# A change to a kernel

A Trainium2 kernel in raw Bass. Each change is traced through the code before it is run; then its result is given, and at the end why.

## The inputs

From the reference program:

~~~python
D_MODEL = 1024
BATCH = 1
SEQ = 256
DEPTH = 2
GRID_W = 64
CTX_LEN = 256
NORM_EPS = 1e-6
MLA_HEADS = 8
MLA_Q_RANK = 256
MLA_KV_RANK = 128
MLA_NOPE = 64
MLA_ROPE = 32
MLA_V = 64
MLA_WIDTH = MLA_HEADS * MLA_V
ROPE_BASE = 10000.0
Q_BLOCK = 128
POOL_WINDOWS = (2, 4, 8, 16)
POOL_WIDTH = 512
POOL_GROUP = POOL_WIDTH // len(POOL_WINDOWS)
GLA_HEADS = 4
GLA_DK = 64
GLA_DV = 128
GLA_KW = GLA_HEADS * GLA_DK
GLA_WIDTH = GLA_HEADS * GLA_DV
GLA_GATE_RANK = 16
GLA_TAU = 16.0
GLA_CHUNK = 64
N_BRANCH = 3
IN_NAMES = ('mla_q', 'mla_kv', 'mla_kr', 'mla_gate', 'pool_x', 'pool_gate',
            'gla_q', 'gla_k', 'gla_v', 'gla_af', 'gla_ab', 'gla_gate', 'merge')
IN_SIZES = (MLA_Q_RANK, MLA_KV_RANK, MLA_ROPE, MLA_WIDTH, POOL_WIDTH, POOL_WIDTH,
            GLA_KW, GLA_KW, GLA_WIDTH, GLA_GATE_RANK, GLA_GATE_RANK, GLA_WIDTH, N_BRANCH * D_MODEL)
D_IN = sum(IN_SIZES)
CHUNK = 64
N_LEFT_CHUNKS = 8
BAND = (N_LEFT_CHUNKS + 1) * CHUNK
HEAD_DIM = 64
def setup_inputs(seed=0):
    out = dict(first_inputs(seed))
    for name, value in second_inputs(seed + 1).items():
        if name != "x":
            out[name + "_2"] = value
    return out
def setup_inputs(seed=0):
    import zlib
    import numpy as np
    out = dict(_drawn_inputs(seed))
    spreads = {}
    factors = {'mla_q_norm': 8.0,
     'mla_kv_norm': 3.703,
     'gla_af_b': 3.636,
     'gla_ab_b': 3.651,
     'rg_b_a_2': 54.526,
     'rg_b_i_2': 27.386}
    for name, (base, spread) in spreads.items():
        noise = np.random.default_rng([zlib.crc32(name.encode()), seed]).standard_normal(out[name].shape)
        drawn = base * np.exp(spread * noise) if base else spread * noise
        out[name] = jnp.asarray(drawn.astype(out[name].dtype))
    for name, factor in factors.items():
        out[name] = (out[name] * factor).astype(out[name].dtype)
    return out
~~~

## The kernel

This version passes the check below. Parts that the changes do not touch are left out, as marked.

~~~python
import itertools
import math
import concourse.bass as bass
from concourse import mybir
from contextlib import ExitStack
P = 128
D = 1024
KT = D // P
SEQ, CTX = 256, 256
TOK = CTX + SEQ
DEPTH = 2
QR, KVR = 256, 128
# ... lines 13 to 56 left out
order = ([0, 1, 2, 3], [1, 0, 3, 2])
def mla_units(l):
    return [(h + e, qb, CTX if qb < 2 else TOK) for h in range(0, HEADS, 2) for qb in range(0 if l == 0 else 2, 4) for e in range(2)]
b2_units = [(h, qb, SEQ) for h in range(HEADS) for qb in range(2)]
# ... lines 61 to 71 stand in the diff
def steps_of(l):
    blocks = ([("z", b) for b in range(8, 12)] + [("g", j) for j in range(4, 12)] + [("z", b) for b in range(2, 6)]
              + [("gv", i) for i in range(2)])
# ... lines 75 to 77 left out
    if l == 0:
        for p in range(MOD_START, MOD_FIRST):
            place[mod_step(p) + 2].append(("m", p))
    return place
def stream():
    order, at = [], {}
    def group(name, plan, first, count):
        at[name] = len(order)
        order.extend(range(2 * plan + first, 2 * plan + first + count))
    def mod_pair(p):
        at["m", 0, p] = len(order)
        order.extend(mod_halves(p))
    for p in range(MOD_START):
# ... lines 91 to 129 left out
    return order, at
STREAM, AT = stream()
WHOLE = {AT["m", 0, p] + c for p in range(MOD_ALL) for c in range(2)}
SPLITS = list(itertools.accumulate(int(k not in WHOLE) for k in range(HALVES)))
def ahead(k, count):
    while k < HALVES - 1 and count:
        k += 1
        count -= k not in WHOLE
# ... lines 138 to 144 stand in the diff
        order.append(k)
        for item in held:
            item[1] -= 1
        order += [j for j, left in held if not left]
        held = [item for item in held if item[1]]
    return order
# ... lines 151 to 155 left out
def free_slots(k):
    if k < MOD_START:
        return [0, 1, 2, 3, 5, 13, 14, 15, 16]
    if k < AT["z", 0, FIRST[0]]:
# ... lines 160 to 189 left out
    slot, nth, before, last, uses = [], [], [], {}, {}
# ... lines 191 to 214 left out
def program(nc, x_t, wstream, small, vecs, consts, rel, consts2, out_t):
# ... lines 216 to 222 left out
    with ExitStack() as ctx:
# ... lines 224 to 227 left out
        def sem(name):
            return ctx.enter_context(nc.semaphore(name))
# ... lines 230 to 260 left out
        CV = [sb(f"CV{i}", a, KT, 32) for i, a in enumerate((even(109), even(133), even(138)))]
        MROW = [sb(f"MROW{i}", a, 512) for i, a in enumerate((even(103), even(78)))]
# ... lines 263 to 323 left out
        BANK = [ctx.enter_context(nc.psum_tensor(f"B{i}", [P, 512], f32)) for i in range(8)]
        S = BANK[4:6]
# ... lines 326 to 351 left out
        hi_ready, lo_ready, halves_done = sem("hi_ready"), sem("lo_ready"), sem("halves_done")
# ... lines 353 to 355 left out
        bank_free = [sem(f"bank_free{i}") for i in range(8)]
        dve_step, act_step, pool_step = sem("dve_step"), sem("act_step"), sem("pool_step")
        cv_ready, select_ready, sel_ready, shift_ready = sem("cv_ready"), sem("select_ready"), sem("sel_ready"), sem("shift_ready")
        sq_added = sem("sq_added")
        soft_ready, sq_ready, sq_sum, rstd_ready = sem("soft_ready"), sem("sq_ready"), sem("sq_sum"), sem("rstd_ready")
        xraw_ready, xh_ready, xl_ready = sem("xraw_ready"), sem("xh_ready"), sem("xl_ready")
# ... lines 362 to 397 left out
            def take(self, b):
                self.n[b] += 1
                return self.n[b]
# ... lines 401 to 403 left out
        where, proj_at, second = {}, {}, []
        @block.sync
        def _(sp):
            def half(k):
                if BEFORE[k]:
                    sp.wait_ge(halves_done, BEFORE[k])
# ... lines 410 to 429 left out
        def _(pool):
            n = Count()
            p = nc.gpsimd
            def link(ins):
                ins.then_inc(pool_step, 1)
                pool.wait_ge(pool_step, n.next(pool_step))
# ... lines 436 to 454 left out
            pool.wait_ge(halves_done, AT["z", 0, FIRST[0]])
# ... lines 456 to 475 left out
            pool.wait_ge(halves_done, AT["wout", 1] + 3)
# ... lines 477 to 488 left out
        def _(pe):
# ... lines 490 to 492 left out
            def take(b, *key):
                count = banks.take(b)
                if count > 1:
                    pe.wait_ge(bank_free[b], count - 1)
                if key:
                    where[key] = (b, count)
                return BANK[b]
            def taken_out(*key):
                b, count = where[key]
                pe.wait_ge(bank_free[b], count)
# ... lines 503 to 510 left out
            def some_columns(k0, outs, xh, xl, kts, between=None):
                for i, kt in enumerate(kts):
                    yield kt
                    for h, out in enumerate(outs):
# ... lines 515 to 520 left out
                        if i == KT - 1:
                            last.then_inc(halves_done, 1)
            def mod_pair(p, bank, cv):
                k = AT["m", 0, p]
                for h in range(k, k + 2):
                    pe.wait_ge(raw_in[SLOT[h]], 16 * NTH[h])
                for j in range(2):
                    for c in range(2):
                        at = 32 * (2 * c + j)
                        last = mm(bank[at:at + 32, :], cv[:, 2 * (p % 4) + j, :], raw_of(k + c)[:, j * 512:(j + 1) * 512],
                                  start=p % 4 == 0, stop=p % 4 == 3, tile_position=(0, at))
                last.then_inc(halves_done, 2)
            def mod_turn(bank, rows):
                for m in range(4):
                    last = mm(bank[:, 4 * m:4 * m + 4], rows[:, m * P:(m + 1) * P], SELT[:, :], start=True, stop=True)
                return last
            def residual_sum(l):
                bank = take(5, "rs", l)
                if l == 0:
                    n.next(sq_ready, KT // 2)
# ... lines 541 to 551 stand in the diff
                for m in range(first, KT - 1):
                    pe.wait_ge(msq_ready, n.at(msq_ready) + m + 1)
                    mm(bank[:, 0:w], ones[:, 0:P], sq[:, m, :], start=False, stop=False)
# ... lines 555 to 557 left out
            def column(k, out, xh, xl):
                pe.wait_ge(lo_ready, SPLITS[k])
                last = product3(out, k, [(kt, xh(kt), xl(kt)) for kt in range(KT)])
                last.then_inc(halves_done, 1)
            def last_column(k, out, xh, xl, w, pb, sq, *key, between=lambda: None):
# ... lines 563 to 570 left out
                last.then_inc(halves_done, 1)
                between()
                post_sum_end(sums, w, sq)
            def first_block(l):
# ... lines 575 to 577 left out
                def ring_take(*key):
                    return take(banks.ring(ring), *key)
                def first_turn(s):
# ... lines 581 to 583 left out
                    mod_turn(bank, MROW[0]).then_inc(sel_ready, 1)
# ... lines 585 to 615 left out
                def gv_blocks(i):
                    outs = [ring_take("gv", l, i, 0), ring_take("gv", l, i, 1)]
                    for half in range(2):
                        k = AT["gv", l, i] + half
                        pe.wait_ge(lo_ready, SPLITS[k])
                        for tb in range(4):
                            bank, rows_ = outs[tb // 2][:, tb % 2 * 256:tb % 2 * 256 + 256], slice(tb * P, (tb + 1) * P)
                            for j in range(4):
                                kt, cols = 4 * half + j, slice(j * 256, (j + 1) * 256)
                                for p, (x, wt) in enumerate(((XH[l], hi_of(k)), (XL[l], hi_of(k)), (XH[l], lo_of(k)))):
                                    last = mm(bank, x[:, kt, rows_], wt[:, cols], start=kt == 0 and p == 0 and tb % 2 == 0,
                                              stop=kt == KT - 1 and p == 2, skip_group_check=True)
                        last.then_inc(halves_done, 1)
# ... lines 629 to 631 left out
                def queries(h):
                    projected(product(ring_take("q", l, h)[:, 0:w],
                                      [(SW[:, (HEADS * k + h) * P:(HEADS * k + h + 1) * P], Z[:, Z_QLAT + k, t])
                                       for k in range(2)]), "q", l, h)
                def keys(h):
                    projected(product(ring_take("k", l, h)[:, :], [(SW[:, SW_MORE + SW_UK + h * NOPE:SW_MORE + SW_UK + (h + 2) * NOPE], Z[:, Z_KV, :])]),
# ... lines 638 to 646 stand in the diff
                mm(bank[:, :], ones[:, 0:P], SQ3[:, 0, :], start=True, stop=True).then_inc(lat_sum, 1)
                bank = take(5, "qsum", l)
# ... lines 649 to 656 stand in the diff
                    projected(product(ring_take("v", l, tb)[:, :], [(Z[:, Z_KV, tb * P:(tb + 1) * P], SW[:, SW_MORE + SW_UV:SW_MORE + SW_UV + 512])]), "v", l, tb)
                taken_out("z", l, Z_MISC)
                pe.wait_ge(const_in, 16)
                projected(product(ring_take("kr", l)[KR:KR + ROPE, 0:SEQ], [(rot, Z[KR:KR + ROPE, Z_MISC, XT])]), "kr", l)
# ... lines 661 to 670 left out
                def score(u):
# ... lines 672 to 674 left out
                    taken_out("k", l, h - h % 2)
# ... lines 676 to 678 left out
                def turn(u):
# ... lines 680 to 748 left out
                def branch(b, i):
# ... lines 750 to 755 left out
                    last.then_inc(halves_done, 1)
# ... lines 757 to 826 left out
                outs3 = [ring_take("W", l, i)[:, 0:w] for i in range(3)]
                for kt in some_columns(k0, outs3, xh, xl, range(KT)):
                    pe.wait_ge(xl_ready, n.next(xl_ready))
                pb, sq = (PB0, SQ) if l == 0 else (PB_, SQ2)
                for i in range(3, 7):
                    column(k0 + i, ring_take("W", l, i)[:, 0:w], xh, xl)
# ... lines 833 to 840 stand in the diff
            def nl(kt, h=0):
                return XL2[:, kt, :]
            def old_part(i, kts):
                k = AT[f"gate_up{i}"]
                out = take(5) if 0 in kts else BANK[5]
# ... lines 846 to 853 left out
            def added_part(i):
# ... lines 855 to 860 left out
                last.then_inc(halves_done, 1)
            def pre_normed(k0, ring):
# ... lines 863 to 874 left out
                last.then_inc(halves_done, 1)
            def token_rows(k, half, outs):
# ... lines 877 to 882 left out
                last.then_inc(halves_done, 1)
            def ffn(i):
# ... lines 885 to 892 left out
                for u in range(FB - TAIL):
# ... lines 894 to 900 left out
                    last.then_inc(halves_done, 1)
# ... lines 902 to 904 left out
                for m in range(KT):
# ... lines 906 to 908 left out
                    for u in range(FB - TAIL, FB):
                        for p, (w, h) in enumerate(((hi_of(k0 + u), HH), (hi_of(k0 + u), HL), (lo_of(k0 + u), HH))):
                            last = mm(outs[m][:, 0:SEQ], w[:, m * P:(m + 1) * P], h[:, u, :], start=False, stop=u == FB - 1 and p == 2)
                        if m == KT - 1:
                            last.then_inc(halves_done, 1)
# ... lines 914 to 916 left out
            def attention():
# ... lines 918 to 951 left out
                def turn(g):
# ... lines 953 to 1016 left out
            def recurrence():
# ... lines 1018 to 1023 left out
                def mixed(k, half):
# ... lines 1025 to 1030 left out
                    last.then_inc(halves_done, 1)
# ... lines 1032 to 1057 left out
        def _(act):
# ... lines 1059 to 1064 left out
            def link(ins):
                ins.then_inc(act_step, 1)
                act.wait_ge(act_step, n.next(act_step))
            def hi_upto(k):
                while split[0] <= min(k, HALVES - 1):
                    h = split[0]
                    split[0] += 1
                    if h not in WHOLE:
                        act.wait_ge(raw_in[SLOT[h]], 16 * NTH[h])
                        A(hi_of(h), raw_of(h), ACT.Copy).then_inc(hi_ready, 1)
            def taken_out(*key):
                b, count = where[key]
                act.wait_ge(bank_free[b], count)
            def free(*key):
                return bank_free[where[key][0]]
            def root(key, src, out, scale, ready):
                b, count = where[key]
# ... lines 1082 to 1084 left out
            def bank_of(*key):
                return BANK[where[key][0]]
# ... lines 1087 to 1092 left out
            A(c_rep(CV[0]), c_pairs(), ACT.Copy).then_inc(cv_ready, 1)
            tables(LN_EXP)
            lam = V[:, VEC["lam"]:VEC["lam"] + KT]
# ... lines 1096 to 1101 stand in the diff
            def first_block(l):
                t, w = query_tokens(l), WIDE[l]
                zg, yh, sg, mg = ZG[l], YH[l], SG[l], MG[l]
                lead = (4 if l == 0 else 5) - 2
                if l == 0:
# ... lines 1107 to 1110 left out
                    hi_upto(AT["z", 0, FIRST[1]])
                else:
                    for k in range(0, KT, 2):
# ... lines 1114 to 1119 stand in the diff
                        act.wait_ge(shift_ready, k // 4 + 1)
                    for e, s in enumerate((CT, XT)):
                        act.wait_ge(xraw_ready, n.next(xraw_ready))
                        A(XH[l][:, k, s], XN[:, k, s], ACT.Identity, bias=MOD[:, 3 * KT * l + k, e:e + 1]).then_inc(xh_ready, 1)
                    if l == 0 and k < 2:
                        hi_upto(AT["z", 0, FIRST[2 + k]])
                hi_upto(AT["g", l, 0] + (3 if l == 0 else 1))
                for i, b in enumerate(FIRST):
                    ts = tokens(l, b)
                    src = bank_of("z", l, b)[:, 0:ts.stop - ts.start]
                    act.wait_ge(halves_done, AT["z", l, b] + 1)
                    if b != Z_MISC:
                        A(SQ3[:, max(0, i - 1), 0:ts.stop - ts.start], src, ACT.Square).then_inc(zsq_ready, 1)
                    A(Z[:, b, ts], src, ACT.Copy).then_inc(free("z", l, b), 1)
                hi_upto(AT["g", l, 0] + 1)
                act.wait_ge(lat_sum, 2 * l + 1)
                root(("kvsum", l), bank_of("kvsum", l)[:, :], RA[:, :], 1.0 / KVR, lat_rstd)
                act.wait_ge(lat_sum, 2 * l + 2)
                root(("qsum", l), bank_of("qsum", l)[:, 0:w], RB[:, 0:w], 1.0 / QR, lat_rstd)
                tables(EXP_TANH)
                def gate_block(j):
                    act.wait_ge(halves_done, AT["g", l, j] + 1)
                    A(zg[:, j, :], bank_of("g", l, j)[:, 0:w], ACT.Tanh, scale=0.5).then_inc(gate_t, 1)
# ... lines 1143 to 1146 left out
                if l == 0:
                    A(c_rep(CV[1]), c_pairs(), ACT.Copy).then_inc(cv_ready, 1)
                for tb in range(4):
                    act.wait_ge(proj_ready, proj_at["v", l, tb])
                    A(VM[:, tb, :], bank_of("v", l, tb)[:, :], ACT.Copy).then_inc(free("v", l, tb), 1)
                act.wait_ge(kr_ready, l + 1)
                A(KB[rows_r, :, :], Z[rows_r, Z_MISC, :].unsqueeze(1).to_broadcast([ROPE, 4, TOK]), ACT.Copy).then_inc(kr_copied, 1)
# ... lines 1154 to 1168 left out
                def keys_on_partitions(u):
# ... lines 1170 to 1174 left out
                    A(PT[:, u % 4, 0:nk], BANK[b][:, 0:nk], ACT.Copy).then_inc(bank_free[b], 1)
                def half_of(kind, i):
                    return AT[kind, l, i]
                for u in range(-2, last_u + 1):
# ... lines 1179 to 1183 left out
                    for kind, i in items:
                        if kind == "z":
                            ts = tokens(l, i)
                            act.wait_ge(halves_done, AT["z", l, i] + 1)
                            A(Z[:, i, ts], bank_of("z", l, i)[:, 0:ts.stop - ts.start], ACT.Copy).then_inc(free("z", l, i), 1)
                        elif kind == "g":
                            gate_block(i)
                        elif kind == "gv":
                            act.wait_ge(halves_done, AT["gv", l, i] + 2)
                            for p in range(2):
                                A(VG[:, 2 * p:2 * p + 2, 256 * i:256 * (i + 1)],
                                  bank_of("gv", l, i, p)[:, :].rearrange("p (a b) -> p a b", a=2), ACT.Copy).then_inc(free("gv", l, i, p), 1)
                    if u >= last_u - 1 and u + 1 <= last_u:
                        keys_on_partitions(u + 1)
                    if items:
                        hi_upto(ahead(half_of(*items[-1]), lead + (items[-1][0] == "gv")))
# ... lines 1200 to 1203 left out
                    if u == last_u - 2:
                        taken_out("lg", l, 1)
                        taken_out("lg", l, 3)
# ... lines 1207 to 1211 left out
                hi_upto(k0 + lead - 1)
                def upper_branch(b):
                    if b == 2:
                        act.wait_ge(ygla_ready, l + 1)
                    elif b == 1:
                        taken_out("pm", l, 3)
# ... lines 1218 to 1224 stand in the diff
                        A(yh[:, j, :], zg[:, 4 * b + j, :], ACT.Copy).then_inc(yh_ready, 1)
                def exponents(u):
# ... lines 1227 to 1236 left out
                for f in range(32):
# ... lines 1238 to 1248 left out
                    if f % 6 == 3 and f < 24:
                        u = f // 6
                        act.wait_ge(kdt_mm, 4 * l + u + 1)
                        A(KDT[:, :, :], bank_of("T", l, u)[:, :].rearrange("p (a b) -> p a b", b=P), ACT.Copy).then_inc(free("T", l, u), 1)
                    if f in (12, 24):
                        j = f // 12 - 1
                        act.wait_ge(go_ready, 4 * l + 2 * j + 2)
                        for e in range(2):
                            src = bank_of("O", l, j, e)[:, 0:w]
                            A(EX[:, 2 * e + j, 0:w], src, ACT.Square).then_inc(og_ready, 1)
                            A(Z[:, Z_GK + j + 2 * e, t], src, ACT.Copy).then_inc(free("O", l, j, e), 1)
                    if f == 13:
                        upper_branch(1)
                    if f == 26:
                        for h in range(GH):
                            b_, count = where["N", l, h]
                            act.wait_ge(og_sum, 4 * l + h + 1)
                            A(EX[:, 2 * (h % 2) + h // 2, 0:w], BANK[b_][:, 0:w], ACT.Ln, bias=EPS, scale=1.0 / GDV).then_inc(bank_free[b_], 1)
# ... lines 1267 to 1270 left out
                    if i < 8:
                        act.wait_ge(halves_done, k + 1)
# ... lines 1273 to 1276 left out
                        A(sg[:, i, :], bank_of("G", l, b, i)[:, 0:w], ACT.Tanh, scale=0.5).then_inc(free("G", l, b, i), 1)
                tables(LN_EXP)
                lead += more(l, 32)
                hi_upto(k0 + 32 + lead)
                for i in range(KT):
                    if i % 2 == 0 and i < 6 and l == 0:
                        hi_upto(k0 + 33 + i // 2 + lead)
                    act.wait_ge(mg_ready, 8 * l + i + 1)
                    A(XH[l][:, i, t], mg[:, i, :], ACT.Copy).then_inc(xh_ready, 1)
                    n.next(xh_ready)
                if l == 0:
                    hi_upto(k0 + 36 + lead)
                if l == 1:
                    hi_upto(k0 + 36 + lead - 2)
                k0 = AT["wout", l]
                if l == 0:
                    act.wait_ge(halves_done, k0 + 1)
                    A(c_rep(CV[2]), c_pairs(), ACT.Copy).then_inc(cv_ready, 1)
                    for m in range(KT):
                        bank, b_ = bank_of("W", 0, m), where["W", 0, m][0]
                        act.wait_ge(halves_done, k0 + m + 1)
# ... lines 1298 to 1306 stand in the diff
                        normed_block(m, where["W", 1, m][0], lambda m: GPOST[:, KT + m, 1:2])
                        if m < KT - 1:
                            hi_upto(k0 + m + lead - 2)
            def take(b):
                banks.take(b)
                return BANK[b]
            def normed_block(m, b, gain):
                A(SQ2[:, m, :], BANK[b][:, 0:SEQ], ACT.Square).then_inc(msq_ready, 1)
                A(M[:, m, :], BANK[b][:, 0:SEQ], ACT.Copy, scale=gain(m)).then_inc(bank_free[b], 1)
            def old_upper(i, k):
                act.wait_ge(halves_done, AT["attn_out"] if i == 0 else AT["rg_out"])
                A(XH2[:, k, :], X[:, k, XT], ACT.Copy, scale=vec("ffnpre", KT * i + k)).then_inc(old_hi, 1)
            def added_upper(i, k, b):
                act.wait_ge(bank_free[b], banks.n[b])
                A(MH[i][:, k, :], M[:, k, :], ACT.Copy, scale=vec("ffnpre", KT * i + k)).then_inc(more_hi, 1)
            def norm_root(b, out, ready, scale=1.0 / D, between=lambda: None):
                take(b)
                act.wait_ge(sum_ready, n.next(sum_ready))
                A(out[:, :], BANK[b][:, 0:SEQ], ACT.Ln, bias=EPS, scale=scale).then_inc(bank_free[b], 1)
# ... lines 1326 to 1328 left out
            def product_out(k0, gain, bank_of):
                for m in range(KT):
                    b = bank_of(m)
                    take(b)
                    act.wait_ge(halves_done, k0 + m + 1)
# ... lines 1334 to 1338 left out
            def next_upper(gain, i=None):
                for c, (k0, k1) in enumerate(CHUNKS):
# ... lines 1341 to 1343 left out
                    for k in range(k0, k1):
                        A(XH2[:, k, :], X[:, k, XT], ACT.Copy, scale=gain(k)).then_inc(nh_ready, 1)
# ... lines 1346 to 1357 left out
            def ffn(i):
# ... lines 1359 to 1375 left out
                for m in range(KT):
                    if m < KT - 1:
                        act.wait_ge(down_ready, n.next(down_ready))
                    else:
                        act.wait_ge(halves_done, k0 + FB)
                    normed_block(m, DOWN[m], lambda k: vec("ffnpost", KT * i + k))
            def attention():
# ... lines 1383 to 1387 left out
                def v_out(k, ring, dst, i, ahead_=LEAD):
                    hi_upto(k + LEAD - 2)
                    act.wait_ge(halves_done, k + 2)
                    for tb in range(2):
                        b = banks.ring(ring)
                        take(b)
                        A(dst[:, tb, 256 * i:256 * (i + 1)], BANK[b][:, 0:256], ACT.Copy, scale=R2C[:, tb:tb + 1]).then_inc(bank_free[b], 1)
# ... lines 1395 to 1397 left out
                A(R2C[:, :], S[0][:, 0:2 * P].rearrange("p (a b) -> p a b", b=P)[:, :, 0], ACT.Copy).then_inc(bank_free[4], 1)
# ... lines 1399 to 1411 left out
                def keys(h):
# ... lines 1413 to 1417 left out
                    A(PT2[:, h % 2, :], BANK[b][:, 0:TW], ACT.Copy).then_inc(bank_free[b], 1)
                def pair(g):
                    take(3)
                    act.wait_ge(a_done, n.at(a_done) + g + 1)
                    A(AH[:, (g + 4) % 8, :], BANK[3][:, 0:SEQ], ACT.Copy).then_inc(ah_ready, 1)
# ... lines 1423 to 1481 left out
                bank_of = lambda m: (0, 1, 2, 6, 7)[m % 5]
                for m in range(KT):
                    if m >= 3:
                        take(bank_of(m))
                    act.wait_ge(halves_done, k0 + m + 1)
# ... lines 1487 to 1490 left out
            def recurrence():
                k0 = AT["rg_x"]
                boundary(lambda k: vec("mixpre", KT + k), k0, more=RG_MORE)
                def upper_conv(j):
                    act.wait_ge(conv_ready, j + 1)
                    A(CH[:, j, :], XC[:, j, :], ACT.Copy).then_inc(conv_hi, 1)
# ... lines 1497 to 1507 left out
                def sigmoids(k, half, dst, bias):
                    act.wait_ge(halves_done, k + 1)
                    for m in range(4 * half, 4 * half + 4):
                        b = mixed_banks.pop(0)
                        A(dst[:, m, :], BANK[b][:, 0:SEQ], ACT.Tanh, bias=vec(bias, m), scale=0.5).then_inc(bank_free[b], 1)
# ... lines 1513 to 1541 left out
                def upper_out(i):
                    r = slice(2 * i, 2 * i + 2)
                    act.wait_ge(y_raw, i + 1)
                    A(CH[:, r, :], XR[:, r, :], ACT.Copy).then_inc(y_hi, 1)
# ... lines 1546 to 1613 left out
        def _(dve):
# ... lines 1615 to 1618 left out
            def link(ins):
                ins.then_inc(dve_step, 1)
                dve.wait_ge(dve_step, n.next(dve_step))
            def wait(s, k=1):
                dve.wait_ge(s, n.next(s, k))
            def lo_upto(k):
                while split[0] <= min(k, HALVES - 1):
                    h = split[0]
                    split[0] += 1
                    if h not in WHOLE:
                        dve.wait_ge(hi_ready, SPLITS[h])
                        v.tensor_tensor(lo_of(h), raw_of(h), hi_of(h).bitcast(f32), ALU.subtract).then_inc(lo_ready, 1)
            def taken_out(*key):
                b, count = where[key]
                dve.wait_ge(bank_free[b], count)
            def free(*key):
                return bank_free[where[key][0]]
            def bank_of(*key):
                return BANK[where[key][0]]
# ... lines 1638 to 1642 left out
            def gain_before(l, k0=0, k1=KT):
                m = (3 * l + 1) * KT
                return v.scalar_tensor_tensor(out=AMOD[:, l * KT + k0:l * KT + k1, :], in0=MOD[:, m + k0:m + k1, :], scalar=1.0,
                                              in1=both("pre", l)[:, k0:k1, :], op0=ALU.add, op1=ALU.mult)
            def gain_after(l):
                m = 3 * l * KT
                return v.scalar_tensor_tensor(out=GPOST[:, l * KT:(l + 1) * KT, :], in0=MOD[:, m + 2 * KT:m + 3 * KT, :], scalar=0.5,
                                              in1=both("post", l), op0=ALU.mult, op1=ALU.mult)
            def mod_group(s, bank):
                src = bank[:, 0:16].rearrange("p (m c j) -> p m c j", m=4, c=2)
                b0 = VEC["mod_b"]
                if s < 2:
                    dst = MOD[:, 0:2 * KT, :].rearrange("p (c h m) j -> p h m c j", c=2, h=2)[:, s]
                    bias = V[:, b0:b0 + 4 * KT].rearrange("p (c h m j) -> p h m c j", c=2, h=2, j=2)[:, s]
                else:
                    dst = MOD[:, KT * s:KT * (s + 1), :].rearrange("p (c m) j -> p m c j", c=2)
                    bias = V[:, b0 + 2 * KT * s:b0 + 2 * KT * (s + 1)].rearrange("p (c m j) -> p m c j", c=2, j=2)
                return v.tensor_tensor(dst, src, bias, ALU.add)
# ... lines 1661 to 1668 left out
            wait(soft_ready)
# ... lines 1670 to 1682 left out
            def lowered(l, k):
                for e, s in enumerate((CT, XT)):
                    wait(xh_ready)
# ... lines 1686 to 1688 left out
            def first_block(l):
# ... lines 1690 to 1692 left out
                if l == 0:
                    def mod_row(s):
                        dve.wait_ge(halves_done, AT["m", 0, 4 * s + 3] + 2)
                        v.tensor_copy(MROW[0][:, :], bank_of("m", s)[:, :]).then_inc(free("m", s), 1)
                    def modulated(s):
                        wait(sel_ready)
                        mod_group(s, bank_of("turn", s)).then_inc(free("turn", s), 1)
# ... lines 1700 to 1709 left out
                    lo_upto(AT["z", 0, FIRST[0]])
                    modulated(0)
                    wait(rstd_ready)
                    scaled(0, 0)
                    lo_upto(AT["z", 0, FIRST[1]])
                    for k in range(4):
                        scaled(0, k + 1) if k < 3 else None
                        lowered(0, k)
                        if k < 2:
                            lo_upto(AT["z", 0, FIRST[2 + k]])
# ... lines 1720 to 1723 left out
                        scaled(0, k + 1) if k < KT - 1 else None
                        lowered(0, k)
# ... lines 1726 to 1731 stand in the diff
                            scaled(1, k)
                        if k > 0:
                            lowered(1, k - 1)
                g0 = AT["g", l, 0]
                lo_upto(g0 + (3 if l == 0 else 1))
                taken_out("z", l, Z_KV)
# ... lines 1738 to 1740 left out
                taken_out("z", l, Z_QLAT + 1)
                dve.wait_ge(lat_rstd, 2 * l + 2)
                for k in range(2):
                    last = v.scalar_tensor_tensor(out=Z[:, Z_QLAT + k, t], in0=Z[:, Z_QLAT + k, t],
                                                  scalar=vec("qn", 2 * l + k), in1=RB[:, 0:w], op0=ALU.mult, op1=ALU.mult)
# ... lines 1746 to 1755 stand in the diff
                                           op0=ALU.add, op1=ALU.mult).then_inc(free("g", l, j), 1)
                def turned_by(x, turned, sine):
# ... lines 1758 to 1760 left out
                def queries(h):
                    dve.wait_ge(proj_ready, proj_at["q", l, h])
                    v.tensor_scalar(QB[:, h % 4, t], bank_of("q", l, h)[:, 0:w], float(QKD) ** -0.5, None,
                                    ALU.mult).then_inc(free("q", l, h), 1)
                    taken_out("q", l, h)
                    turned_by(QB[rows_r, h % 4, XT], QB[rows_t, h % 4, XT], sin_t).then_inc(rope_ready, 1)
                def keys(h):
                    dve.wait_ge(proj_ready, proj_at["k", l, h])
# ... lines 1769 to 1784 stand in the diff
                dve.sem_inc(free("kr", l), 1)
                queries(0)
                keys(0)
                gate_block(2)
                lo_upto(g0 + 2 + lead)
                queries(1)
                gate_block(3)
                lo_upto(g0 + 3 + lead)
# ... lines 1793 to 1799 left out
                def maxima(u):
                    nk = units[u][2]
                    dve.wait_ge(s1_ready, s0 + u + 1)
                    v.tensor_reduce(STAT[:, u % 2, 0:1], bank_of("s", l, u)[:, 0:nk], AX, ALU.max, negate=True).then_inc(s1_max, 1)
# ... lines 1804 to 1827 left out
                for u in range(-2, last_u + 1):
# ... lines 1829 to 1855 left out
                    if u == last_u - 4:
                        for g in range(4):
                            wait(pm_ready)
                            v.scalar_tensor_tensor(out=zg[:, 4 + g, :], in0=bank_of("pm", l, g)[:, 0:w], scalar=vec("pscale", 4 * l + g),
                                                   in1=zg[:, 4 + g, :], op0=ALU.mult, op1=ALU.mult).then_inc(free("pm", l, g), 1)
                    if u == last_u - 3:
                        for i in (0, 2, 1, 3):
                            wait(lg_mm)
                            v.tensor_scalar(LG[:, i, :], bank_of("lg", l, i)[:, :], vec("gab", 4 * l + i), None,
                                            ALU.add).then_inc(free("lg", l, i), 1)
# ... lines 1866 to 1870 left out
                def lower_branch(b):
                    for j in range(4):
                        wait(yh_ready)
# ... lines 1874 to 1905 left out
                def masked(u):
                    d, j = unit_of(u)
                    mask = C[:, C_MASK + P * d:C_MASK + P * (d + 1)].unsqueeze(1).to_broadcast([P, nc_, P])
                    for e in range(2):
                        wait(att_mm)
                        v.scalar_tensor_tensor(out=GA[:, e, 0:nc_, :], in0=bank_of("A", l, u, e)[:, 0:w].rearrange("p (a b) -> p a b", b=P),
                                               scalar=3.0e38, in1=mask, op0=ALU.min, op1=ALU.mult).then_inc(free("A", l, u, e), 1)
                def states(u):
# ... lines 1914 to 1916 left out
                    wait(st_mm)
# ... lines 1918 to 1925 left out
                    last.then_inc(free("S", l, u), 1)
                def normed_output():
                    wait(og_rstd)
# ... lines 1929 to 1939 left out
                def branch(b, i):
                    dve.wait_ge(halves_done, k0 + 12 * b + 8 + i + 1)
                    for m in (2 * i, 2 * i + 1):
                        taken_out("G", l, b, m)
                        v.scalar_tensor_tensor(out=(sg if b else mg)[:, m, :], in0=sg[:, m, :], scalar=1.0, in1=bank_of("P", l, b, m)[:, 0:w],
                                               op0=ALU.add, op1=ALU.mult).then_inc(free("P", l, b, m), 1)
                    if b:
                        for m in (2 * i, 2 * i + 1):
                            taken_out("P", l, b, m)
                            v.tensor_tensor(mg[:, m, :], mg[:, m, :], sg[:, m, :], ALU.add).then_inc(mg_step if b == 1 else mg_ready, 1)
                def lower_merged(i):
                    for m in (2 * i, 2 * i + 1):
                        wait(xh_ready)
                        v.tensor_tensor(XL[l][:, m, t], mg[:, m, :], XH[l][:, m, t].bitcast(f32), ALU.subtract).then_inc(xl_ready, 1)
# ... lines 1954 to 1962 stand in the diff
                        decayed(f // 6)
                    if f == 27:
                        normed_output()
                    if f == 29:
                        lower_branch(2)
                    lo_upto(k0 + f + lead + more(l, f))
# ... lines 1969 to 1980 left out
                for i in range(4):
                    if l == 0:
                        lo_upto(k0 + 32 + i + lead)
                    branch(2, i)
                    if i:
                        lower_merged(i - 1)
# ... lines 1987 to 1993 stand in the diff
                        v.tensor_tensor(M0[:, r, :], M0[:, r, :], RB[:, :].unsqueeze(1).to_broadcast([P, 2, TOK]), ALU.mult).then_inc(mr_step, 1)
                        n.next(mr_step)
# ... lines 1996 to 2002 left out
                else:
                    lo_upto(k0 + KT - 2 + lead - 2)
            def take(b):
                banks.take(b)
                return BANK[b]
            def boundary(gain, i=None):
                take(4)
                wait(r1_ready)
# ... lines 2011 to 2020 left out
                def lower_parts(c):
                    for k in range(*CHUNKS[c]):
                        wait(nh_ready)
# ... lines 2024 to 2032 left out
                if gain:
# ... lines 2034 to 2036 left out
                    wait(xsq_ready, KT // 2)
# ... lines 2038 to 2041 left out
            def old_lower(i, ks):
                for k in ks:
                    wait(old_hi)
                    v.scalar_tensor_tensor(out=XL2[:, k, :], in0=X[:, k, XT], scalar=vec("ffnpre", KT * i + k),
                                           in1=XH2[:, k, :].bitcast(f32), op0=ALU.mult, op1=ALU.subtract).then_inc(old_lo, 1)
            def added_lower(i, k0):
                for m in range(KT):
                    wait(more_hi)
# ... lines 2050 to 2053 left out
            def first_of_sum(i):
# ... lines 2055 to 2057 left out
                dve.wait_ge(halves_done, k0 + 1)
# ... lines 2059 to 2064 left out
            def first_evictions(k_next, more=0):
                lo_upto(k_next + LEAD - 1 + more)
                take(5)
                wait(r2_ready)
            def ffn(i):
# ... lines 2070 to 2072 left out
                for h in range(2 * FB):
# ... lines 2074 to 2076 left out
                    dve.wait_ge(halves_done, k0 + h + 1)
# ... lines 2078 to 2084 left out
                    else:
# ... lines 2086 to 2088 left out
                        wait(silu_ready)
# ... lines 2090 to 2096 left out
            def attention():
# ... lines 2098 to 2101 left out
                def q_or_k(k, j, block, ring):
                    b = banks.ring(ring)
                    bank = take(b)
                    dve.wait_ge(halves_done, k + 1)
# ... lines 2106 to 2125 left out
                def stick(h):
# ... lines 2127 to 2129 left out
                    wait(w_soft)
# ... lines 2131 to 2133 left out
                def lower_pair(g):
                    take(3)
                    wait(ah_ready)
                    block_ = (g + 4) % 8
                    v.tensor_tensor(AL[:, block_, :], BANK[3][:, 0:SEQ], AH[:, block_, :].bitcast(f32), ALU.subtract).then_inc(bank_free[3], 1)
# ... lines 2139 to 2154 left out
                def front(h):
# ... lines 2156 to 2159 left out
                    wait(score_ready)
# ... lines 2161 to 2164 left out
                def back(h):
                    p = TT_[:, h % 4, :]
                    wait(e_ready)
# ... lines 2168 to 2177 left out
                wait(bt_ready, HEADS)
# ... lines 2179 to 2197 left out
            def recurrence():
# ... lines 2199 to 2210 left out
                def column_in(j):
                    b = banks.ring(RING)
                    bank = take(b)
                    dve.wait_ge(halves_done, k0 + j + 1)
# ... lines 2215 to 2218 left out
                def gate(j):
                    b = banks.ring(RING)
                    bank = take(b)
                    dve.wait_ge(halves_done, rg_gate_of(j) + 1)
# ... lines 2223 to 2339 left out
def kernel(**inputs):
# ... lines 2341 to 2350 left out
    def rows(w):
# ... lines 2352 to 2418 left out
~~~

## The check

Each version is built for the chip and then run in the instruction-level simulator with its race detector on. The run must end, and the outputs must be finite and agree with the reference within bounds. A version can fail by a data race, a semaphore race, a deadlock, NaN or inf, wrong values, a read of memory that it has not written, or a refusal by the build. The simulator fills memory that was never written with NaN and refuses most reads of bytes that still belong to an earlier tile.

## Change 1, to the kernel above

~~~diff
--- before.py
+++ after.py
@@ -61,11 +61,12 @@
 FIRST = (0, 1, 6, 7)
 PROJECTED = (((0, 0, "q"), (1, 0, "k"), (3, 1, "q")), ((0, 0, "q"), (0, 0, "k"), (1, 1, "q")))
 ROWS_AT = {}
-MOD_START, MOD_FIRST, MOD_ALL = 8, 20, 24
+MOD_START, MOD_FIRST, MOD_ALL = 8, 16, 24
+MOD_SET = (0, 1, 2, 5, 3, 4)
 def mod_step(p):
-    return (p - MOD_START) * 8 // 3
+    return (p - MOD_START) * 3
 def mod_halves(p):
-    s, rows_ = p // 4, p % 4
+    s, rows_ = MOD_SET[p // 4], p % 4
     at = [4 * quarter + rows_ for quarter in ((s, s + 2) if p < MOD_START else (2 * s, 2 * s + 1))]
     return [2 * PLAN["mod", 0] + a if a < 24 else 2 * PLAN["mod", 1] + a - 24 for a in at]
 ROWS_AT.update({mod_step(p): p // 4 for p in range(MOD_START, MOD_FIRST) if p % 4 == 3})
@@ -138,7 +139,13 @@
     return k
 def asked_for():
     order, held = [], []
+    first_z = list(range(AT["z", 1, FIRST[0]], AT["z", 1, FIRST[-1]] + 1))
+    second_mod = AT["m", 0, MOD_FIRST + 4]
     for k in range(AT["z", 0, FIRST[-1]] + 1, HALVES):
+        if k == second_mod:
+            order += first_z
+        if k in first_z:
+            continue
         if k in WHOLE and k < AT["merge", 0]:
             held.append([k, 2])
             continue
@@ -541,11 +548,20 @@
                     pe.wait_ge(sq_added, 1)
                     mm(bank[:, :], ones[:, 0:P], SQ[:, 0, :], start=True, stop=True).then_inc(sq_sum, 1)
                     return
+                rows = take(7, "m", 5)
                 for k in range(KT):
                     if k % 2 == 0:
+                        mod_pair(MOD_FIRST + 4 + k // 2, rows, CV[2])
+                        if k == 0:
+                            late_turn(4)
                         pe.wait_ge(sq_ready, n.next(sq_ready))
                     last = mm(bank[:, :], ones[:, 0:P], SQ[:, k, :], start=k == 0, stop=k == KT - 1)
                 last.then_inc(sq_sum, 1)
+                late_turn(5)
+            def late_turn(s):
+                bank = take(4, "turn", s)
+                taken_out("m", s)
+                mod_turn(bank, MROW[1]).then_inc(sel_ready, 1)
             def post_sum_part(bank, w, pb, sq, first):
                 pe.wait_ge(acc_ready, n.next(acc_ready))
                 mm(bank[:, 0:w], ones[:, 0:P], pb[:, :], start=True, stop=False)
@@ -638,9 +654,9 @@
                               "k", l, h)
                 rot = C[KR:KR + ROPE, C_ROT:C_ROT + ROPE]
                 def modulation_turn(s):
-                    bank = ring_take("turn", s) if s == 5 else take(2, "turn", s)
+                    bank = take(2, "turn", s)
                     taken_out("m", s)
-                    mod_turn(bank, MROW[s // 5]).then_inc(sel_ready, 1)
+                    mod_turn(bank, MROW[0]).then_inc(sel_ready, 1)
                 gate_block(0)
                 bank = take(4, "kvsum", l)
                 pe.wait_ge(zsq_ready, n.next(zsq_ready))
@@ -649,8 +665,6 @@
                 pe.wait_ge(zsq_ready, n.next(zsq_ready, 2))
                 product(bank[:, 0:w], [(ones[:, 0:P], SQ3[:, 1 + k, 0:w]) for k in range(2)]).then_inc(lat_sum, 1)
                 gate_block(1)
-                if l == 1:
-                    modulation_turn(5)
                 pe.wait_ge(wide_ready, 4 * (l + 1))
                 pe.wait_ge(lat_ready, n.next(lat_ready, 2))
                 for tb in range(4):
@@ -833,8 +847,8 @@
                 last_column(k0 + 7, ring_take("W", l, 7)[:, 0:w], xh, xl, w, pb, sq, "ps", l)
                 if l == 0:
                     pe.wait_ge(cv_ready, 3)
-                    bank = take(6, "m", 5)
-                    for p in range(MOD_FIRST, MOD_ALL):
+                    bank = take(6, "m", 4)
+                    for p in range(MOD_FIRST, MOD_FIRST + 4):
                         mod_pair(p, bank, CV[2])
             def nh(kt, h=0):
                 return XH2[:, kt, :]
@@ -1096,6 +1110,10 @@
             link(A(LT[:, 0, :], lam, ACT.Abs))
             link(A(LT[:, 0, :], LT[:, 0, :], ACT.Exp, scale=-1.0))
             A(LT[:, 0, :], LT[:, 0, :], ACT.Ln, bias=1.0).then_inc(soft_ready, 1)
+            def late_rows(s):
+                b, count = where["m", s]
+                act.wait_ge(halves_done, AT["m", 0, 4 * s + 3] + 2)
+                A(MROW[1][:, :], BANK[b][:, :], ACT.Copy).then_inc(bank_free[b], 1)
             def residual_root(l):
                 act.wait_ge(sq_sum, l + 1)
                 root(("rs", l), BANK[5][:, :], RA[:, :], 1.0 / D, rstd_ready)
@@ -1114,6 +1132,8 @@
                         act.wait_ge(x_mid, k // 2 + 1)
                         A(SQ[:, k:k + 2, :], X[:, k:k + 2, :], ACT.Square).then_inc(sq_ready, 1)
                         hi_upto(AT["z", 1, FIRST[0]] + min(3, k // 2 + 1))
+                    act.wait_ge(sel_ready, 5)
+                    late_rows(5)
                     residual_root(1)
                 for k in range(KT):
                     if l == 0 and k % 4 == 0:
@@ -1218,7 +1238,7 @@
                     if b > 0:
                         act.wait_ge(halves_done, k0 + 12 * b)
                     elif l == 0:
-                        act.wait_ge(sel_ready, 5)
+                        act.wait_ge(sel_ready, 4)
                     for j in range(4):
                         if b == 0:
                             taken_out("av", l, j)
@@ -1298,9 +1318,10 @@
                         A(SQ[:, m, :], bank[:, :], ACT.Square).then_inc(msq_ready, 1)
                         A(M0[:, m, CT], bank[:, CT], ACT.Copy, scale=GPOST[:, m, 0:1])
                         A(M0[:, m, XT], bank[:, XT], ACT.Copy, scale=GPOST[:, m, 1:2]).then_inc(bank_free[b_], 1)
-                        hi_upto(k0 + min(5 + m, 7) if m < 5 else k0 + 11 + m)
+                        hi_upto(k0 + min(5 + m, 7) if m < 5 else k0 + 19 + m)
                     act.wait_ge(sum_ready, n.next(sum_ready))
                     root(("ps", 0), BANK[4][:, :], RB[:, :], 0.25 / D, r1_ready)
+                    late_rows(4)
                 else:
                     for m in range(KT):
                         act.wait_ge(halves_done, k0 + m + 1)
@@ -1726,6 +1747,11 @@
                     constants_made()
                 else:
                     lo_upto(AT["z", 1, FIRST[-1]])
+                    for s in (4, 5):
+                        wait(sel_ready)
+                        mod_group(MOD_SET[s], bank_of("turn", s)).then_inc(free("turn", s), 1)
+                    taken_out("turn", 5)
+                    gain_before(1)
                     wait(rstd_ready)
                     for k in range(KT + 1):
                         if k < KT:
@@ -1746,10 +1772,10 @@
                 last.then_inc(lat_ready, 1)
                 def mod_rows(s):
                     dve.wait_ge(halves_done, AT["m", 0, 4 * s + 3] + 2)
-                    v.tensor_copy(MROW[s // 5][:, :], bank_of("m", s)[:, :]).then_inc(free("m", s), 1)
+                    v.tensor_copy(MROW[0][:, :], bank_of("m", s)[:, :]).then_inc(free("m", s), 1)
                 def mod_columns(s):
                     wait(sel_ready)
-                    mod_group(s, bank_of("turn", s)).then_inc(free("turn", s), 1)
+                    mod_group(MOD_SET[s], bank_of("turn", s)).then_inc(free("turn", s), 1)
                 def gate_block(j):
                     wait(gate_t)
                     v.scalar_tensor_tensor(out=zg[:, j, :], in0=zg[:, j, :], scalar=1.0, in1=bank_of("g", l, j)[:, 0:w],
@@ -1769,16 +1795,10 @@
                     for e in range(2):
                         last = v.tensor_copy(KB[0:NOPE, (h + e) % 4, :], bank_of("k", l, h)[NOPE * e:NOPE * (e + 1), :])
                     last.then_inc(free("k", l, h), 1)
-                if l == 1:
-                    mod_rows(5)
                 gate_block(0)
                 lo_upto(g0 + lead)
                 gate_block(1)
                 lo_upto(g0 + 1 + lead)
-                if l == 1:
-                    mod_columns(5)
-                    taken_out("turn", 5)
-                    gain_after(1)
                 dve.wait_ge(proj_ready, proj_at["kr", l])
                 turned_by(Z[rows_r, Z_MISC, XT], bank_of("kr", l)[rows_r, 0:SEQ], sin).then_inc(kr_ready, 1)
                 dve.wait_ge(kr_ready, l + 1)
@@ -1954,9 +1974,9 @@
                 lo_upto(k0 + lead - 1)
                 decays(0)
                 if l == 0:
-                    taken_out("turn", 4)
+                    taken_out("turn", 3)
                     gain_after(0)
-                    gain_before(1)
+                    gain_after(1)
                 for f in range(32):
                     b, i = f // 12, f % 12
                     if f % 6 == 1 and f < 24:
@@ -1987,7 +2007,7 @@
                 lower_merged(3)
                 k0 = AT["wout", l]
                 if l == 0:
-                    lo_upto(k0 + 18)
+                    lo_upto(k0 + 26)
                     wait(r1_ready)
                     def scaled_out(c):
                         r = slice(2 * c, 2 * c + 2)
~~~

### Trace

1. Hunks in order.
- Constants: `MOD_FIRST` 20 to 16, new `MOD_SET`, `mod_step` now `(p-8)*3`, `mod_halves` remapped.
- `asked_for`: the four first z halves of layer 1 are requested before pair 20.
- PE `residual_sum(1)`: takes bank 7 for "m",5, runs pairs 20..23 with CV[2], and runs turns 4 and 5 in bank 4 from MROW[1]. `modulation_turn` uses MROW[0] and bank 2 only, and turn 5 in the block is gone.
- PE after wout 0: bank 6 holds "m",4, pairs 16..19 only.
- ACT: `late_rows` copies a bank to MROW[1]. There is a wait on `sel_ready` 5, the branch wait becomes 4, and the hi_upto offset goes from 11 to 19.
- DVE: groups 4 and 5 and `gain_before(1)` move to the start of block 1. `gain_after(1)` moves to layer 0, block 5's rows and columns are removed, and `lo_upto` goes from 18 to 26.

2. Indices. Groups 0..5 carry sets 0,1,2,5,3,4. For p=8, s=2 and the quarters are 4,5, giving a=16 and 20. For p=12, s=5 and the quarters are 10,11, giving a=40 and 44, hence plan "mod",1 offsets 16 and 20. For p=16, s=3 gives a=24 and 28. For p=23, s=4 gives a=35 and 39. All 48 halves are named once. `mod_step` gives 0,3,...,21, so `place` gets 2..23, below the old top of 31. ROWS_AT becomes {9:2, 21:3}. The unseen consumers of ROWS_AT keep at least the old spacing to the end of the units.

3. Do the gains read the right sets? `gain_after(0)` reads MOD[2KT:3KT] (set 2, group 2). `gain_after(1)` reads MOD[5KT:6KT] (set 5, group 3). Both follow `taken_out("turn", 3)`, and DVE handles the groups in order. `gain_before(1)` reads MOD[4KT:5KT] (set 4, group 5) after `taken_out("turn", 5)`. ACT's bias for layer 1 reads MOD[3KT+k] (set 3, group 4), and ACT waits on `xraw_ready`, which DVE raises later. The values are right.

4. Semaphore `sel_ready`. Turns 0..3 make it 4, late turn 4 makes 5 and late turn 5 makes 6. ACT's branch wait is 4, matching the removed early fifth turn. DVE waits `n.next` for 5, then 6. ACT waits 5 before `late_rows(5)` overwrites MROW[1], so turn 4's read of MROW[1] is done. This count closes.

5. Could the PE, ACT and DVE chain deadlock?
- PE after pair 19 enters `residual_sum(1)`: take(5), take(7), pair 20, then `late_turn(4)`. That needs bank 4 freed by ACT's `root(("ps",0)...)` and bank 6 freed by `late_rows(4)`. ACT reaches both after `sum_ready`, which PE raised before pair 16.
- ACT then squares on `x_mid` 1..4, which DVE produces after `r1_ready`. PE takes `sq_ready` at k=0,2,4,6 around pairs 20..23.
- ACT waits for `sel_ready` 5, available after PE k=0. It then waits for halves_done at pair 23 plus 2, available at PE k=6.
- PE `late_turn(5)` needs bank 4 freed by DVE's group 4. DVE first runs `lo_upto` through the fourth z half, whose hi is made by ACT at k=4. That depends on raw data requested before pair 20.
- ACT's `residual_root(1)` needs `sq_sum`, raised before `late_turn(5)`.
No cycle appears. Slot choice is in omitted lines: four z halves are held while eight mod halves stream, and whether a mod half gets a slot awaiting a z half cannot be seen.

6. Prefetch offsets. Wout has 8 halves, then 16 mod halves, so the first z is k0+24. hi_upto at m=5,6,7 reaches k0+24,25,26, and the old k0+16,17,18 were the same z halves. `lo_upto(k0+26)` matches the old k0+18. WHOLE halves are skipped in both, so split-buffer use is unchanged.

7. PSUM. Bank 6 and bank 7 writes by PE follow `take` waits, and ACT reads follow halves_done. Bank 4's turn 4 and turn 5 are separated by DVE's free. Two modulation groups never share a bank at the same time. ACT copies fp32 PSUM to SBUF, which is legal. The four row strips at 32*(2c+j) are unchanged.

8. CV[2] lives longer. ACT writes it once, and PE reads it through pair 23. DVE's scaled(1) writes come after `rstd_ready`, itself after `sq_sum`, which PE issues after pair 23. The x_mid-stage DVE writes could already overlap the old pairs 20..23 after `r1_ready`, so their disjointness was already needed.

9. MROW[1] at even(78) is now written right after the ps root, while DVE may be scaling M0 and ACT later writes SQ. Formerly its first write was inside block 1, after those uses. What shares 78 is in omitted lines, so this stays open as a risk.

10. DVE same-engine dependence. The new sequence is:
`taken_out("turn", 5)` / `gain_before(1)` / `wait(rstd_ready)` / `scaled(1, k)`, with k=0 first. `gain_before(1)` writes AMOD[:, 8:16, :], the gain of layer 1, and carries no increment. Is anything between it and the first `scaled(1, 0)` tied to its completion? `rstd_ready` comes from ACT's root, which needs `sq_sum` and `late_rows(5)`. PE's turn 5 also needs `late_rows(5)`, but ACT never waits for DVE's group 5 or the gain. So `rstd_ready` can be met before, during or after the gain.

11. Does that matter on this engine? The Trainium skill's VectorE page says the DRAIN does not make a same-engine read-after-write safe, and that a `[P,1]` result used as the next op's per-partition scalar was read stale in every trial without a semaphore. The kernel follows that rule: `link` increments `dve_step` and waits, and the diff itself waits `taken_out("turn", 5)` for DVE's own MOD write before `gain_before(1)` reads it. In the earlier version `gain_before(1)` ran before the 32-step merge loop, with many waits on later DVE results before its use. The move removes that distance.

12. Can `scaled` close this? Its body is omitted. It must use the layer gain AMOD somewhere: ACT adds only the MOD bias to XN, and XH is made from XN with no scale. A wait inside `scaled` on the gain would need an increment from `gain_before(1)` or from a later DVE instruction; the call has none, and the diff puts no DVE instruction with one before `scaled(1, 0)`. A wait there on an earlier event would not cover it either.

13. Weighing. Indices, counts and the cross-engine chain close. The DVE write of AMOD, followed by its unfenced read in `scaled(1, 0)`, is met on every schedule and has no ordering increment. MROW[1]'s earlier lifetime and the slot allocation are only possible faults behind it. The forecast is a data race on AMOD at the start of layer 1.

Verdict before the run: it fails with a data race (chance of passing: 27 in 100).

### Result

The version failed with a data race.

~~~text
RaceCondition: Single-core race (core 0)
READ(AMOD_53) without proper synchronization with prior op WRITE(AMOD_53) which is DVE instruction #503, but this READ is only synchronized with DVE instructions through #502.
Prior Instruction I-15148 : DVE TensorScalarPtr wait:S[bank_free4]>=25 out=[dt.float32@AMOD_53_set+16:[[32, 128], [1, 16]]] in=[dt.float32@MOD_52_set+64:[[96, 128], [1, 16]], 1, dt.float32@V_50_set+120:[[297, 128], [1, 8], [0, 2]]] op0=AluOpType.add reverse0=False op1=AluOpType.mult reverse1=False apply_transpose=False is_tensor_scalar_addr=False is_scalar_tensor_tensor=True is_tensor_tensor_scan=False negate_second_output=False 
Current Instruction I-15150 : DVE TensorScalarPtr wait:S[rstd_ready]>=2 out=[dt.float32@XN_165_set:[[4096, 128], [1, 256]]] in=[dt.float32@X_49_set:[[4096, 128], [1, 256]], dt.float32@AMOD_53_set+16:[[32, 128], [1, 1]], dt.float32@RA_170_set:[[512, 128], [1, 256]]] op0=AluOpType.mult reverse0=False op1=AluOpType.mult reverse1=False apply_transpose=False is_tensor_scalar_addr=False is_scalar_tensor_tensor=True is_tensor_tensor_scan=False negate_second_output=False  update:S[xraw_ready]++1
~~~

## Trying a fix

Steps 10 to 12 found this fault. The prior write, DVE #503, is `gain_before(1)` into AMOD from element 16; the `scaled` read behind `rstd_ready` >= 2 is ordered only through #502. The repair must wait for the gain's completion; `link` on `dve_step` does so.

~~~diff
--- before.py
+++ after.py
@@ -1752,5 +1752,5 @@
                         mod_group(MOD_SET[s], bank_of("turn", s)).then_inc(free("turn", s), 1)
                     taken_out("turn", 5)
-                    gain_before(1)
+                    link(gain_before(1))
                     wait(rstd_ready)
                     for k in range(KT + 1):
~~~

`gain_before` returns its instruction, and `link` gives it an increment and waits for that count before any `scaled(1, k)`, so every read of the layer 1 gain is ordered. The wait depends only on the DVE itself and cannot close a cycle. The open risks are older ones that the race may have hidden: what shares the memory of `MROW[1]`, now written earlier, and the slots of the held z halves. They leave a moderate doubt. Chance of passing: 70 in 100.

The patched version passed the check.

The pass confirms that the ordering of the gain was the one fault the check met; the patched version was not run on a chip. The patch cures it: the read now follows the gain's own completion. It keeps the whole change and adds only this one ordering. The wait on `dve_step` could also stand after `wait(rstd_ready)`, before the first `scaled(1, k)`, which no run tested.

## Why change 1 failed

The deciding rule is on the Trainium skill's VectorE page: the DRAIN does not make a same-engine read-after-write safe. The page's measured case is a `[P,1]` result of `tensor_reduce`, read stale as the next op's scalar in every trial without a semaphore; the write here is another instruction with 16 elements per partition, and no chip run of it is shown. In the starting kernel the gain ran before the merge loop, and later waits on the DVE's own subsequent increments, such as `taken_out("P", l, b, m)`, covered it. A chip can be harmed when `rstd_ready` is already met; how often that happens here was not run.

The trace in hindsight. Steps 10 to 12 decided it and hold, with the right pair of accesses. Step 12 rested on the omitted body of `scaled`, inferring its AMOD read from ACT adding only a bias; the message confirms it. Step 5 left slot choice open and step 9 left the sharing of `even(78)` open. The patched version leaves both as the change made them and passed, so the simulator met no race or deadlock there; this says nothing about a chip. Step 8's remark about DVE writes near the old pairs 20 to 23 also leaned on unprinted addresses.

When a change alters what stands between a DVE write and a later DVE read of the same bytes, check that an explicit drain stands between them or that a wait between them is met by that write's own increment or a later DVE compute instruction's; a wait on another engine's result counts only if that result follows such an increment.
